# A change to a kernel

A Trainium2 kernel in raw Bass. Each change is traced through the code before it is run; then its result is given, and at the end why.

## The inputs

From the reference program:

~~~python
D_MODEL = 2048
BATCH = 1
SEQ = 256
DEPTH = 2
CHUNK = 64
Q_BLOCK = 128
N_A = DEPTH // 2
N_B = DEPTH - N_A
CONV_E = D_MODEL
CONV_WIDTH = 31
DIFF_HEADS = 8
DIFF_HEAD_DIM = 128
DIFF_QK = DIFF_HEADS * 2 * DIFF_HEAD_DIM
DIFF_V = DIFF_HEADS * 2 * DIFF_HEAD_DIM
EPS = 1e-6
DEPTH_2 = 1
SB_HEADS = 8
SB_HEAD_DIM = 128
SB_WIDTH = SB_HEADS * SB_HEAD_DIM
MLA_HEADS = 8
MLA_NOPE_DIM = 128
MLA_ROPE_DIM = 64
MLA_QK_DIM = MLA_NOPE_DIM + MLA_ROPE_DIM
MLA_V_DIM = 128
MLA_WIDTH = MLA_HEADS * MLA_V_DIM
Q_LORA_RANK = 512
KV_LORA_RANK = 256
ROPE_THETA = 10000.0
D_MIX = SB_WIDTH + MLA_WIDTH
IN_SPLITS = (SB_WIDTH, SB_WIDTH, SB_WIDTH, SB_WIDTH,
             Q_LORA_RANK, KV_LORA_RANK, MLA_ROPE_DIM, MLA_WIDTH)
D_IN = sum(IN_SPLITS)
_drawn_inputs = setup_inputs
def setup_inputs(seed=0):
    out = dict(first_inputs(seed))
    for name, value in second_inputs(seed + 1).items():
        if name != "x":
            out[name + "_2"] = value
    return out
def setup_inputs(seed=0):
    import zlib
    import numpy as np
    out = dict(_drawn_inputs(seed))
    spreads = {}
    factors = {'a_norm_g': 3.519,
     'a_ln_g': 4.238,
     'a_ln_b': 4.827,
     'kv_norm_g': 4.303,
     'k_norm_g': 5.376,
     'b_norm_g': 4.44,
     'b_q_norm_g': 5.962,
     'b_lambda': 4.225,
     'b_subln_g': 21.717,
     'q_norm_w_2': 30.462,
     'kv_norm_w_2': 19.667,
     'pre_norm_w_2': 2.962,
     'post_norm_w_2': 49.4}
    for name, (base, spread) in spreads.items():
        noise = np.random.default_rng([zlib.crc32(name.encode()), seed]).standard_normal(out[name].shape)
        drawn = base * np.exp(spread * noise) if base else spread * noise
        out[name] = __import__('jax').numpy.asarray(drawn.astype(out[name].dtype))
    for name, factor in factors.items():
        out[name] = (out[name] * factor).astype(out[name].dtype)
    return out
~~~

## The kernel

This version passes the check below. Parts that the changes do not touch are left out, as marked.

~~~python
import math
import numpy as np
import concourse.bass as bass
from concourse import mybir
from contextlib import ExitStack
F32 = mybir.dt.float32
F32R = mybir.dt.float32r
ACT = mybir.ActivationFunctionType
ALU = mybir.AluOpType
AX = mybir.AxisListType
P = 128
SEQ = 256
TT = SEQ // P
D = 2048
KT = D // P
NC = 512
TAPS = 31
PAD = TAPS - 1
EPS = 1e-6
DH = 128
ROT = 64
HEADS = 8
LAM_INIT = 0.8 - 0.6 * math.exp(-0.3 * (2 - 1))
MASKED = -2.0 ** 100
ROPE_THETA = 10000.0
UP = list(range(KT))
CHUNKS = []
for j in range(4):
    CHUNKS += [("a_w_in", j * NC, NC, UP, "A", 0), ("a_w_in", D + j * NC, NC, UP, "A", 0)]
CHUNKS += [("a_w_in", 2 * D + j * NC, NC, UP, "A", 0) for j in range(4)]
CHUNKS += [("a_w_out", j * NC, NC, UP, "B", 0) for j in range(4)]
CHUNKS += [("w_kv", j * NC, NC, UP, "A", 0) for j in range(8)]
CHUNKS += [("b_w_in", j * NC, NC, UP, "B", 0) for j in range(8)]
CHUNKS += [("b_w_out", j * NC, NC, UP, "A", 0) for j in range(4)]
IN2 = dict(sb_q=0, sb_k=1024, sb_v=2048, sb_gate=3072, c_q=4096, c_kv=4608, mla_gate=4928)
CHUNKS += [("w_in_2", IN2["c_q"], 512, UP, "B", 0), ("w_in_2", IN2["c_kv"], 320, UP, "B", 0)]
CHUNKS += [("w_q_up_2", DH, NC, UP[:4], "A", 0)]
CHUNKS += [("w_q_up_2", 4 * j * (DH + ROT), NC, UP[:4], "A", 0) for j in range(2)]
CHUNKS += [("w_kv_up_2", 4 * j * 2 * DH, NC, UP[:2], "A", 4) for j in range(2)]
CHUNKS += [("w_kv_up_2", 4 * j * 2 * DH + DH, NC, UP[:2], "A", 4) for j in range(2)]
for part in ("sb_q", "sb_k", "sb_v", "mla_gate", "sb_gate"):
    CHUNKS += [("w_in_2", IN2[part] + j * NC, NC, UP, "B", 0) for j in range(2)]
CHUNKS += [("w_out_2", j * NC, NC, UP[8:] + UP[:8], "A", 0) for j in range(4)]
C_Z, C_OUT, C_K, C_V, C_Q, C_ZB, C_OUTB = 8, 12, 16, 20, 24, 28, 32
C_CQ, C_CKV, C_QR, C_QN, C_KN, C_VN, C_SBQ, C_SBK, C_SBV, C_MG, C_SG, C_OUT2 = 36, 37, 38, 39, 41, 43, 45, 47, 49, 51, 53, 55
TURNED = set(range(C_QN, C_VN))
BY_HEADS = {C_QR: (DH + ROT, ROT)}
BY_HEADS.update({c: (DH + ROT, DH) for c in range(C_QN, C_KN)})
BY_HEADS.update({c: (2 * DH, DH) for c in range(C_KN, C_SBQ)})
NCH = len(CHUNKS)
SEVEN = [dict(c=C_V + 2, which="A", quads=(0, 2, 4, 6), kept=0), dict(c=C_Q, which="B", quads=(3, 5), kept=1),
         dict(c=C_OUT2 + 1, which="A", quads=(3, 5), kept=2)]
LATE = [dict(c=C_SBQ, which="B", quads=(2, 4, 6), col1=(2, 3), col2=(0, 1), more=(4, 5, 7), turned="qu1"),
        dict(c=C_SBK, which="B", quads=(2, 4, 6), col1=(4, 5), col2=(2, 3), more=(7, 0, 1), turned="sq1"),
        dict(c=C_SBV, which="B", quads=(2, 4, 6), col1=(0, 1), col2=(4, 5), more=(7, 2, 3), turned="sk1")]
RES = [dict(c=C_OUT + 2, which="B", quads=(3, 5))]
RES_PAIRS = max(len(g["quads"]) for g in RES)
LATE_BANKS = {}
for g in LATE:
    LATE_BANKS[g["c"]], LATE_BANKS[g["c"] + 1] = g["col1"], g["col2"]
LATE_SUMS = max(len(g["quads"]) for g in LATE)
LATE_PLAIN = 2 * min(len(g["quads"]) for g in LATE)
SIDE_BY_SIDE = RES + SEVEN[:2] + LATE + SEVEN[2:]
for g in SIDE_BY_SIDE:
    plain = [i for i in range(KT // 2) if i not in g["quads"]]
    order, tiles = [0] * KT, CHUNKS[g["c"]][3]
    for n, i in enumerate([*g["quads"], *plain]):
        order[2 * i:2 * i + 2] = tiles[2 * n:2 * n + 2]
    for c in (g["c"], g["c"] + 1):
        CHUNKS[c] = CHUNKS[c][:3] + (order,) + CHUNKS[c][4:]
IN_SEVEN = {c: n for n, g in enumerate(SEVEN) for c in (g["c"], g["c"] + 1)}
IN_RES = {c: n for n, g in enumerate(RES) for c in (g["c"], g["c"] + 1)}
IN_LATE = {c: n for n, g in enumerate(LATE) for c in (g["c"], g["c"] + 1)}
UNITS = [(c, i) for c in range(NCH) for i in range(len(CHUNKS[c][3]) // 2)]
for first in (C_OUT, C_OUTB):
    n = UNITS.index((first, 0))
    UNITS[n:n + 16] = [(first + c, 2 * g + i) for g in range(4) for c in range(2) for i in range(2)]
for g in SIDE_BY_SIDE:
    n = UNITS.index((g["c"], 0))
    at, to = g["quads"][0], g["quads"][-1] + 1
    UNITS[n:n + 16] = ([(g["c"] + c, i) for c in range(2) for i in range(at)]
                       + [(g["c"] + c, i) for i in range(at, to) for c in range(2)]
                       + [(g["c"] + c, i) for c in range(2) for i in range(to, 8)])
UNITS[0:8] = [(0, 0), (1, 0), (0, 1), (1, 1), (0, 2), (0, 3), (1, 2), (1, 3)]
UNITS[8:16] = [(c, i) for c in range(2) for i in range(4, 8)]
DONE = [max(u for u, (c, _) in enumerate(UNITS) if c == n) + 1 for n in range(NCH)]
JUST_DONE = {u: c for c, u in enumerate(DONE)}
FIRST = [next(u for u, (c, _) in enumerate(UNITS) if c == n) for n in range(NCH)] + [len(UNITS)]
NU = len(UNITS)
for g in SIDE_BY_SIDE:
    g["units"] = [UNITS.index((g["c"], i)) for i in g["quads"]]
SEVEN_AT = {u: n for n, u in enumerate(u for g in SIDE_BY_SIDE for u in g["units"])}
# ... lines 93 to 99 stand in the diff
KEEP_AT = [FIRST[C_V + 2] - 8, FIRST[C_Q] - 1]
LATE_ACTS_AT = [DONE[C_OUTB + 1] + at for at in (4, 5, 6)] + [DONE[C_OUTB + 3] + 5]
LATE_DIFF_AT = [[DONE[C_OUTB + 2] + at for at in (3, 4, 5, 7)], [DONE[C_OUTB + 3] + at for at in (3, 3, 4, 8)]]
HALF_SPLIT = {u + 1 for u in SEVEN_AT}
RAW, RAW_WIDE, PARTS = 4, 6, 3
WIDE_FROM, WIDE_TO = 0, 100
RAW_SLOT = [u % (RAW_WIDE if WIDE_FROM <= u < WIDE_TO else RAW) for u in range(NU)]
LOADS = [2 if c in BY_HEADS else 1 for c, _ in UNITS]
RAW_LOADED = [16 * sum(LOADS[v] for v in range(u + 1) if RAW_SLOT[v] == RAW_SLOT[u]) for u in range(NU)]
RAW_PREV = [max([v for v in range(max(0, u - 8), u) if RAW_SLOT[v] == RAW_SLOT[u]], default=None) for u in range(NU)]
AHEAD = PARTS - 1
LAST = FIRST[NCH - 1]
KEPT = [LAST + s for s in range(4, 8)]
PARTS_WIDE, WIDE_SPLIT = 5, range(15, 105)
PART_SLOT = [u % (PARTS_WIDE if u in WIDE_SPLIT else PARTS) for u in range(NU)]
PART_PREV = [max([v for v in range(max(0, u - 10), u) if PART_SLOT[v] == PART_SLOT[u]], default=None) for u in range(NU)]
SPLIT_AT = [v - AHEAD - min((max(v - WIDE_SPLIT[PARTS - 1], 0) + 1) // 2, PARTS_WIDE - PARTS) * (v in WIDE_SPLIT) for v in range(NU + PARTS_WIDE)]
def splits_at(u):
    if u > LAST:
        return {1: [LAST + 3, LAST + 4], 2: [LAST + 5, LAST + 6], 3: [LAST + 7]}.get(u - LAST, [])
    return [v for v in range(u + AHEAD, u + PARTS_WIDE) if SPLIT_AT[v] == u]
CONV_FROM = [19, 35, 51, 67]
POOL_FROM, POOL_TO = 18, 92
LO_BY_POOL = [POOL_FROM <= u < POOL_TO for u in range(NU)]
LO_READY = [("w_lo_pool" if LO_BY_POOL[u] else "w_lo_ready", LO_BY_POOL[:u + 1].count(LO_BY_POOL[u])) for u in range(NU)]
PAIRS, SUMS, ADDENDS = [6, 6, 6, 7], 5, 3
PAIR_FROM = [sum(PAIRS[:j]) for j in range(5)]
SOLO_TAPS, PAIR_TAPS = [], []
for n in PAIRS:
    paired = [1 + i * (TAPS - 1) // (2 * n) for i in range(2 * n)]
    SOLO_TAPS.append([tap for tap in range(TAPS) if tap not in paired])
    PAIR_TAPS.append(paired)
    assert len(SOLO_TAPS[-1]) + 2 * n == TAPS
CONV_TO = 92
ACT_LEAD, DVE_LEAD, PAIR_LAG = -15, 30, 5
PE_ROOM = {u: 27 + 9 * (u % 16 == 3) + 9 * (u in (40, 56, 72, 88)) for u in range(16, CONV_TO + 4)}
ACT_ELSE = {u: 10 + {0: 12, 4: 10, 8: 12}.get(u % 16, 0) for u in range(16, CONV_TO)}
DVE_ELSE = {u: (0 if LO_BY_POOL[u + AHEAD] else 12) + {0: 12, 9: 12}.get(u % 16, 0) for u in range(16, CONV_TO)}
CONV_OPS = {u: [] for u in range(CONV_FROM[0], CONV_TO)}
PAIRS_AT = {u: [] for u in range(CONV_FROM[0], CONV_TO)}
STATS_AT = []
def plan_convolution():
    act_at = dve_at = pe_at = 0
    made, halves, added, taken = [], 0, 0, [0] * 4
    for u in range(CONV_FROM[0], CONV_TO):
        pe_at += PE_ROOM[u]
        act_at, dve_at = act_at + ACT_ELSE[u], dve_at + DVE_ELSE[u]
        while len(made) < PAIR_FROM[4] and act_at < pe_at + ACT_LEAD:
            j = max(i for i in range(4) if PAIR_FROM[i] <= len(made))
            if u < CONV_FROM[j] or len(made) - added >= SUMS:
                break
            PAIRS_AT[u].append((j, len(made) - PAIR_FROM[j], halves % 2))
            halves += 1
            if halves % 2 == 0:
                made.append(u)
            act_at += 17
        act_at = max(act_at, pe_at - 12)
        while dve_at < pe_at + DVE_LEAD and added + sum(taken) < PAIR_FROM[4] + sum(len(t) for t in SOLO_TAPS):
            j = max(i for i in range(4) if PAIR_FROM[i] <= added)
            if j == len(STATS_AT) and added < len(made) and made[added] + PAIR_LAG <= u and taken[j]:
                CONV_OPS[u] += [(j, "add", added - PAIR_FROM[j], i) for i in (0, 2)]
                dve_at, added = dve_at + 12, added + 1
                continue
            j = len(STATS_AT)
            if u < CONV_FROM[j] or taken[j] == len(SOLO_TAPS[j]) - (added < PAIR_FROM[j + 1]):
                break
            kind = "first" if not taken[j] else "tap" if taken[j] + 1 < len(SOLO_TAPS[j]) else "last"
            CONV_OPS[u] += [(j, kind, SOLO_TAPS[j][taken[j]], k) for k in range(4)]
            dve_at, taken[j] = dve_at + 16, taken[j] + 1
            if taken[j] == len(SOLO_TAPS[j]):
                STATS_AT.append(u + (1 if j == 3 else 4))
        dve_at = max(dve_at, pe_at - 30)
    assert added == PAIR_FROM[4] and [len(t) for t in SOLO_TAPS] == taken, (added, taken)
plan_convolution()
MOMENTS_AT = STATS_AT[3]
# ... lines 175 to 189 left out
HG_AT = {"mg": [FIRST[C_MG + 1] + 5, FIRST[C_SG] + 5], "sg": [FIRST[C_SG + 1] + 5, FIRST[C_OUT2] + 4]}
# ... lines 191 to 215 left out
BY_DVE = set(range(C_SBQ, C_MG)) | set(range(C_OUT, C_V)) | set(range(C_Q, C_ZB)) | set(range(C_OUTB, C_CQ)) | set(range(C_OUT2, NCH))
# ... lines 217 to 246 left out
def hybrid_program(nc, t, out):
    with ExitStack() as ctx:
        def sb(name, shape, dt=F32):
            return ctx.enter_context(nc.sbuf_tensor(name, shape, dt))
        S = {n: ctx.enter_context(nc.semaphore(n)) for n in SEMS}
# ... lines 252 to 256 left out
        hi = {"B": sb("actB_hi", [P, KT, SEQ], F32R)}
        lo = {"B": sb("actB_lo", [P, KT, SEQ], F32R)}
        with nc.sbuf_tensor("room_a", [P, KT * SEQ], F32) as room_a:
            pass
        hi["A"] = sb("actA_hi", [P, KT, SEQ], F32R)
# ... lines 262 to 282 left out
        after = sb("after", [P, P], F32R)
# ... lines 284 to 295 left out
        aux = sb("aux", [P, 14592])
        PS = ctx.enter_context(nc.psum_tensor("PS", [P, 8, NC], F32))
        def view(at, *shape):
            n = int(np.prod(shape))
            a = aux[:, at:at + n]
# ... lines 301 to 316 left out
        H8 = HEADS * SEQ
        qn_t, kn_t, qr_t = view(0, HEADS, SEQ), view(H8, HEADS, SEQ), view(2 * H8, HEADS, SEQ)
        v_mla, sq_t, sk_t = view(3 * H8, TT, HEADS * DH), view(4 * H8, HEADS, SEQ), view(5 * H8, HEADS, SEQ)
        v_sb, kr_t = view(6 * H8, TT, HEADS * DH), view(7 * H8, SEQ)
        yw = view(0, TT, D)
        post_gain = aux[:, 2 * H8:3 * H8]
# ... lines 323 to 349 left out
        def rows_of(room, at, step, n, w):
            return room[:, at:at + n * step].rearrange("p (a b) -> p a b", a=n)[:, :, 0:w]
# ... lines 352 to 356 left out
        def d_v(room, h):
            return room[:, 2 * KT * SEQ:3 * KT * SEQ].rearrange("p (t n) -> p t n", t=TT)[:, :, 256 * h:256 * h + 256]
# ... lines 359 to 361 left out
        def act_hi(which, k):
            return hi[which][:, k, :]
# ... lines 364 to 368 left out
        def split_slot(u):
            w = CHUNKS[UNITS[u][0]][2]
            if u in KEPT:
                m = KEPT.index(u)
                return (hi["B"].rearrange("p k s -> p (k s)")[:, 2 * w * m:2 * w * (m + 1)],
# ... lines 374 to 380 left out
        def seven_acts(n):
            return aux[:, KT * SEQ:KT * SEQ + 512 * n].rearrange("p (k t n) -> p k t n", k=2 * n, t=TT)
        def seven_acts_hi(n):
            return aux_r[:, KT * SEQ:KT * SEQ + 512 * n].rearrange("p (m q n) -> p m q n", m=4, q=n)
        def seven_sums(room, n):
            return room[:, KT * SEQ + 2048:KT * SEQ + 2048 + 512 * n].rearrange("p (m q n) -> p m q n", m=4, q=n)
        def flat_a(part):
            return part["A"].rearrange("p k s -> p (k s)")
        def res_sums(room, at):
            return room[:, at:at + 512 * RES_PAIRS].rearrange("p (m q n) -> p m q n", m=4, q=RES_PAIRS)
        def res_join(i):
            return aux[:, i * NC:(i + 1) * NC]
        def flat_b(part):
            return part["B"].rearrange("p k s -> p (k s)")
# ... lines 395 to 397 left out
        def late_diffs(lo_part):
            at, n = 4 * NC + 512 * LATE_SUMS, (12 - LATE_PLAIN) * P
            return [aux_r[:, 6 * H8 + lo_part * n:6 * H8 + (lo_part + 1) * n],
                    flat_a(lo if lo_part else hi)[:, at:at + 4 * P]]
# ... lines 402 to 412 left out
        def sum_room(n, half, all_r):
            g = BY_PARTS[n]
            if n >= OUT_FROM:
                at = (3, 6)[(n - OUT_FROM) % 2] * H8 + half * 2 * NC
                return (aux_r if all_r else aux)[:, at:at + 2 * NC]
            if n >= LATE_FROM:
                if (n - LATE_FROM) % 2 == 0:
                    return (flat_a(hi) if all_r else room_a)[:, half * 2 * NC:(half + 1) * 2 * NC]
                at = (1 + half) * H8 if g["c"] == C_SBV else 5 * H8 + half * 2 * NC
                return (aux_r if all_r else aux)[:, at:at + 2 * NC]
            if n % 2:
                return (aux_r if all_r else aux)[:, (3 * KT * SEQ + half * 2 * NC):(3 * KT * SEQ + (half + 1) * 2 * NC)]
            if g["c"] in IN_RES:
                return (aux_r if all_r else aux)[:, half * 2 * NC:(half + 1) * 2 * NC]
            if g["c"] >= C_Q:
                room = hi["A"].rearrange("p k s -> p (k s)") if all_r else room_a
                return room[:, half * 2 * NC:(half + 1) * 2 * NC]
            return (aux_r if all_r else aux)[:, 2 * KT * SEQ:3 * KT * SEQ].rearrange("p (t n) -> p t n", t=TT)\
# ... lines 431 to 435 left out
        def sum_pair_hi(n, half):
            if n >= OUT_FROM and (n - OUT_FROM) % 2 == 0:
                return aux_r[:, 5 * H8 + half * 2 * NC:5 * H8 + (half + 1) * 2 * NC]
# ... lines 439 to 443 left out
        def out_sums(room):
            return room[:, 0:512 * OUT_PAIRS].rearrange("p (m q n) -> p m q n", m=4, q=OUT_PAIRS)
        def joined(c, tok):
            if c >= C_OUT2:
                return yw[:, tok, (c - C_OUT2) * NC:(c - C_OUT2 + 1) * NC]
# ... lines 449 to 566 left out
        def _(act):
# ... lines 568 to 579 left out
            def split(u):
# ... lines 581 to 587 left out
                if u in KEPT:
                    chunk_done(act, C_OUT2 + 2)
# ... lines 590 to 678 left out
            for u, (c, s) in enumerate(UNITS):
# ... lines 680 to 735 left out
                if u == LATE_ACTS_AT[3] - 2:
                    act.wait_ge(S["late_acts"], 1)
                    chunk_done(act, C_CQ - 1)
                    nc.scalar.activation(flat_a(hi)[:, 4 * NC:4 * NC + 512 * LATE_SUMS],
                                         aux[:, 5 * H8:5 * H8 + 512 * LATE_SUMS], ACT.Copy)\
                        .then_inc(S["late_acts_hi"], 1)
                for i in range(2):
                    if u == LATE_DIFF_AT[i][2] + 1:
                        act.wait_ge(S["late_diff"], i + 1)
                        part = late_diffs(0)[i]
                        nc.scalar.activation(part, aux[:, 4 * H8:4 * H8 + part.shape[-1]], ACT.Copy)\
                            .then_inc(S["late_diff_hi"], 1)
                for n, m in enumerate(KEEP_PAIRS):
                    if u == KEEP_AT[n] + 3:
                        act.wait_ge(S["sevens_acts"], n + 1)
                        nc.scalar.activation(seven_acts_hi(m), seven_sums(aux, m), ACT.Copy)\
                            .then_inc(S["sevens_acts_hi"], 1)
                for n, g in enumerate(SEVEN):
                    if u == DONE[g["c"] + 1] + 1 and g["c"] < C_Q:
                        act.wait_ge(S["sevens_joined"], joins(g["c"] + 1))
                        for tok in range(TT):
                            at = (g["c"] - C_V) * NC
                            a = vals[:, tok, at:at + 2 * NC]
                            nc.scalar.activation(a, a, ACT.Copy, scale=r_x1[:, tok:tok + 1])\
                                .then_inc(S["chunk_read_act"], 1)
                if u in SQUARES_AT:
                    tok = SQUARES_AT.index(u)
                    if tok == 0:
                        act.wait_ge(S["x_rows_loaded"], 16 * len(ROWS_LOAD_AT))
                        act.wait_ge(S["lo_ready"], LO_NO["x7"] + 1)
                    nc.scalar.activation(conv[:, 8 * tok:8 * tok + 8, :].rearrange("p a b -> p (a b)"),
                                         x_res[:, tok, :], ACT.Square,
                                         accum_out=root["x"]["ss"][:, tok:tok + 1])\
                        .then_inc(S["x_squared"], 1)
                if u == SQUARES_AT[1]:
                    guess("x")
                if u == SQUARES_AT[1] + 1:
                    want(SIGMOID)
                if u == ROPE_AT + 3:
                    want(EXP_LN)
                    act.wait_ge(S["lam_in"], 1)
                    nc.scalar.activation(lam_exps, lam_sums, ACT.Exp).then_inc(S["lam_exp"], 1)
                    act.wait_ge(S["angle_ready"], 1)
                    nc.scalar.activation(rope[:, 2, :, :], rope[:, 0, :, :], ACT.Sin)
                    nc.scalar.activation(rope[:, 3, :, :], rope[:, 0, :, :], ACT.Sin, scale=0.5)\
                        .then_inc(S["sines_ready"], 1)
                    table[0] = None
                done = JUST_DONE.get(u, C_Z)
                if done < C_Z and done % 2 == 0:
                    j = done // 2
                    act.wait_ge(S["x_scale_ready"], 1)
                    if j:
                        act.wait_ge(S["y_ready"], j)
                    evacuate(done, stage_at(0), ACT.Copy, r_x)
                if done < C_Z and done % 2:
                    j = done // 2
                    if j:
                        transposed(act, f"y{j - 1}")
                    ins = evacuate(done, lambda tok: chunk_bank(done, tok), ACT.Sigmoid, r_x, last=False)
                    ins.then_inc(S["sig_ready"], 1)
                if s == 3 and 2 <= c <= C_Z and c % 2 == 0:
                    j = c // 2 - 1
                    copy_pairs(f"y{j}", lambda i: y_pad[:, 4 * j + 2 * i:4 * j + 2 * i + 2, PAD:PAD + SEQ], 1.0)
                if u == MOMENTS_AT - 2:
                    want(EXP_LN)
                if u == MOMENTS_AT:
                    guess("ln")
                    want(SILU)
                if u == MOMENTS_AT + 2:
                    act.wait_ge(S["moments_full"], 1)
                    nc.scalar.activation(moments.rearrange("p a b -> p (a b)"), PS[:, 6, :], ACT.Copy)\
                        .then_inc(S["moments_ready"], 1)
                if u - 1 in NORM_AT:
                    j = NORM_AT.index(u - 1)
                    want(SILU)
                    act.wait_ge(S["normed"], j + 1)
                    for k in range(4 * j, 4 * j + 4):
                        ins = nc.scalar.activation(conv[:, k, :], conv[:, k, :], ACT.Silu,
                                                   scale=gain("a_ln_g", k), bias=gain("a_ln_b", k))
                    ins.then_inc(S["silu_ready"], 1)
                if u in Z_EVAC_AT:
                    j = Z_EVAC_AT.index(u)
                    if j == 0:
                        act.wait_ge(S["y_ready"], 4)
                    if j == 1:
                        transposed(act, "y3")
                    if j == 2:
                        act.wait_ge(S["conv_ready"], 3)
                    evacuate(C_Z + j, z_stage(j), ACT.Silu, r_x)
                if u - 1 in Z_AT:
                    j = Z_AT.index(u - 1)
                    for i in range(2):
                        act.wait_ge(S["t_multiplied"], MUL_NO[f"z{j}"] * 2 + i + 1)
# ... lines 829 to 838 stand in the diff
                    nc.scalar.activation(res_sums(aux_r, 8704), res_sums(aux, 10752), ACT.Copy)\
                        .then_inc(S["res_acts_hi"], 1)
                if u in W_AT:
                    j = W_AT.index(u)
                    transposed(act, f"w{j}")
                    for i in range(2):
                        ins = nc.scalar.activation(x1_t[:, 4 * j + 2 * i:4 * j + 2 * i + 2, :], bank_pair(i),
                                                   ACT.Copy)
                    ins.then_inc(S["x1_kept"], 1)
                    hi_parts(f"w{j}", "A", 4 * j, "kv_norm_g")
                if u == FIRST[C_K] + 2:
                    act.wait_ge(S["x1_ready"], 4)
                    squares_of_rows("x1", 0)
                if u == FIRST[C_K] + 5:
                    squares_of_rows("x1", 1)
                if u == FIRST[C_K] + 6:
                    guess("x1")
                if s == 4 and C_K <= c < C_V:
                    j = c - C_K
                    act.wait_ge(S["x1_kept"], j + 1)
                    for k in range(4 * j, 4 * j + 4):
                        ins = nc.scalar.activation(act_hi("B", k), x1_t[:, k, :], ACT.Copy,
                                                   scale=gain("b_norm_g", k))
                        if k % 2:
                            ins.then_inc(S["t_hi_ready"], 1)
                if u == KEEP_AT[0] - 1:
                    act.wait_ge(S["lo_ready"], LO_NO["b1"] + 1)
                    for k in range(2 * KEEP_PAIRS[0]):
                        ins = nc.scalar.activation(x1_t[:, k, :], x1_t[:, k, :], ACT.Copy, scale=gain("kv_norm_g", k))
                    ins.then_inc(S["sevens_whole"], 1)
                for m, c0, j, dst, scale in ([("k", C_K, j, k_t, 1.0) for j in range(4)]
                                             + [("q", C_Q, j, q_t, qk_gain) for j in range(4)]):
                    if u == STAGED[m, j][0]:
                        source_done(act, c0 + j)
                        if j >= 2:
                            transposed(act, f"{m}{j - 2}")
                        elif m == "k" and j == 0:
                            transposed(act, "z3")
                            act.wait_ge(S["x1_scale_ready"], 1)
                        elif m == "q":
                            transposed(act, f"k{j + 2}")
                        for tok in range(TT):
                            ins = nc.scalar.activation(stage[:, j % 2, tok, :], chunk_source(c0 + j, tok),
                                                       ACT.Square, scale=r_x1[:, tok:tok + 1])
                        ins.then_inc(S["sumsq_ready"], 1)
                    if u == STAGED[m, j][1]:
                        guess(f"{m}{j}")
                    if u == STAGED[m, j][2]:
                        copy_pairs(f"{m}{j}", lambda i: dst[:, 4 * j + 2 * i:4 * j + 2 * i + 2, :], scale)
                if s == 0 and C_V < c <= C_V + 4 and c - 1 not in IN_SEVEN:
                    j = c - C_V - 1
                    evacuate(c - 1, lambda tok: vals[:, tok, j * NC:(j + 1) * NC], ACT.Copy, r_x1)
                h, b = divmod(u - DIFF_FROM, DIFF_STEP)
                if 0 <= h < HEADS:
                    if b == 1:
                        want(EXP_LN)
                        act.wait_ge(S["d_negmax"], h + 1)
                        for m in range(2):
                            for tok, (f, e) in enumerate(((0, 128), (128, 384))):
                                i = 2 * m + tok
                                ins = nc.scalar.activation(work[:, m, f:e], PS[:, 6 + m, f:e], ACT.Exp,
                                                           bias=neg_max[:, i:i + 1],
                                                           accum_out=sums[:, i:i + 1])
                        ins.then_inc(S["d_exp"], 1)
                h, b = divmod(u - DIFF_FROM + 3, DIFF_STEP)
                if 0 <= h < HEADS and b == 0:
                    if h >= 2:
                        act.wait_ge(S["d_out"], h - 1)
                    nc.scalar.activation(d_v_hi(h), d_v(aux, h), ACT.Copy).then_inc(S["d_v_hi"], 1)
                h, b = divmod(u - DIFF_FROM - DIFF_STEP, DIFF_STEP)
                if 0 <= h < HEADS and b == 0:
                    act.wait_ge(S["on_ready"], h + 1)
                    for tok in range(TT):
                        ins = nc.scalar.activation(o_squares, heads_out[:, h % 4, tok, :],
                                                   ACT.Square, accum_out=root[f"o{h}"]["ss"][:, tok:tok + 1])
# ... lines 914 to 1026 left out
                for m, c0, k0 in (("mg", C_MG, 8), ("sg", C_SG, 0)):
# ... lines 1028 to 1032 left out
                    if u in HG_AT[m]:
                        j = HG_AT[m].index(u)
                        gated = qn_t if m == "mg" else sq_t
                        for i in range(2):
                            act.wait_ge(S["t_multiplied"], MUL_NO[f"{m}{j}"] * 2 + i + 1)
                            nc.scalar.activation(hi["A"][:, k0 + 4 * j + 2 * i:k0 + 4 * j + 2 * i + 2, :],
                                                 gated[:, 4 * j + 2 * i:4 * j + 2 * i + 2, :], ACT.Copy)\
                                .then_inc(S["t_hi_ready"], 1)
                if C_OUT2 <= JUST_DONE.get(u, 0) < NCH - 1:
                    source_done(act, JUST_DONE[u])
                    squares_of_output(JUST_DONE[u], JUST_DONE[u] - C_OUT2)
# ... lines 1044 to 1066 left out
        def _(dve):
# ... lines 1068 to 1117 left out
                n = SEVEN_AT[u]
                dve.wait_ge(S["sums_hi"], 2 * n + half + 1)
                V.tensor_tensor(sum_pair_lo(n, half), sum_pair(n, half),
                                sum_pair_hi(n, half).bitcast(F32), ALU.subtract).then_inc(S["sums_lo"], 1)
            def seven_of_acts(n, step):
                m, which = KEEP_PAIRS[n], "AB"[n]
                a, sums_of = seven_acts(m), seven_sums(aux, m)
                a11, a12, a21, a22 = a[:, 0::2, 0, :], a[:, 1::2, 0, :], a[:, 0::2, 1, :], a[:, 1::2, 1, :]
                s1, s2, s3, s4 = (sums_of[:, i, :, :] for i in range(4))
                if step == 0 and n:
                    V.tensor_tensor(a.rearrange("p k t n -> p k (t n)"), hi[which][:, 0:2 * m, :].bitcast(F32),
                                    lo[which][:, 0:2 * m, :].bitcast(F32), ALU.add).then_inc(S["sevens_whole"], 1)
                if step == 1:
                    dve.wait_ge(S["sevens_whole"], n + 1)
                    link(V.tensor_tensor(s1, a21, a22, ALU.add))
                    V.tensor_tensor(s3, a11, a21, ALU.subtract)
                if step == 2:
                    link(V.tensor_tensor(s2, s1, a11, ALU.subtract))
                    V.tensor_tensor(s4, a12, s2, ALU.subtract).then_inc(S["sevens_acts"], 1)
                if step == 4:
                    dve.wait_ge(S["sevens_acts_hi"], n + 1)
                    V.tensor_tensor(seven_sums(aux_r, m), sums_of, seven_acts_hi(m).bitcast(F32), ALU.subtract)\
                        .then_inc(S["sevens_acts_lo"], 1)
            def join_sevens(n, g, part):
                c11, c12, _, c22 = (joined(g["c"] + half, tok) for tok in range(TT) for half in range(2))
                if part == 0:
                    dve.wait_ge(S["sevens_first"], n + 1)
                    link(V.tensor_tensor(c12, PS[:, 5, :], c11, ALU.add))
                    note(V.tensor_tensor(c22, PS[:, 6, :], c12, ALU.add))
                else:
                    dve.wait_ge(S["dve_chain"], n_chain[0])
                    note(V.tensor_tensor(c22, PS[:, 7, :], c22, ALU.add))
                    note(V.tensor_tensor(c12, PS[:, 7, :], c12, ALU.add))
            def finish_sevens(c):
                chunk_done(dve, c)
                dve.wait_ge(S["dve_chain"], n_chain[0])
                first = c == SEVEN[IN_SEVEN[c]]["c"]
                for tok in range(TT):
                    ins = V.tensor_tensor(joined(c, tok), chunk_bank(c, tok), joined(c + 1 if first and tok else c, tok),
                                          ALU.add)
                ins.then_inc(S["sevens_joined"], 1)
            def res_acts(step):
                a11, a12, a21, a22 = (conv[:, half:2 * RES_PAIRS:2, tok * P:(tok + 1) * P]
                                      for tok in range(TT) for half in range(2))
                sums_of = res_sums(aux, 10752)
                s1, s2, s3, s4 = (sums_of[:, i, :, :] for i in range(4))
                if step == 0:
                    dve.wait_ge(S["units_done"], WIDE_SPLIT[-1] + 1)
                    dve.wait_ge(S["lo_ready"], LO_NO["z1"] + 1)
                    link(V.tensor_tensor(s1, a21, a22, ALU.add))
                    V.tensor_tensor(s3, a11, a21, ALU.subtract)
                if step == 1:
                    link(V.tensor_tensor(s2, s1, a11, ALU.subtract))
                    V.tensor_tensor(s4, a12, s2, ALU.subtract).then_inc(S["res_acts"], 1)
                if step == 2:
                    dve.wait_ge(S["res_acts_hi"], 1)
                    V.tensor_tensor(res_sums(aux_r, 10752), sums_of, res_sums(aux_r, 8704).bitcast(F32), ALU.subtract)\
                        .then_inc(S["res_acts_lo"], 1)
            def res_of(c, tok):
                j = (c - C_OUT) % 4
                return x_res[:, tok, j * NC:(j + 1) * NC]
            def join_res(n, g, part):
                c = g["c"]
                if part == 0:
                    dve.wait_ge(S["res_first"], n + 1)
                    note(V.tensor_tensor(res_of(c, 0), res_join(0), res_of(c, 0), ALU.add))
                    link(V.tensor_tensor(res_join(1), PS[:, 5, :], res_join(0), ALU.add))
                    link(V.tensor_tensor(res_join(2), PS[:, 6, :], res_join(1), ALU.add))
                    note(V.tensor_tensor(res_of(c, 1), res_join(2), res_of(c, 1), ALU.add))
                else:
                    dve.wait_ge(S["dve_chain"], n_chain[0])
                    for tok in range(TT):
                        note(V.tensor_tensor(res_of(c + 1, tok), res_join(1 + tok), res_of(c + 1, tok), ALU.add))
                    dve.wait_ge(S["dve_chain"], n_chain[0])
                    for tok in range(TT):
# ... lines 1193 to 1202 stand in the diff
                    dve.wait_ge(S["m_out"], HEADS)
                    link(V.tensor_tensor(room.rearrange("p (k s) -> p k s", s=SEQ),
                                         hi["A"][:, 8:8 + 2 * OUT_PAIRS, :].bitcast(F32),
                                         lo["A"][:, 8:8 + 2 * OUT_PAIRS, :].bitcast(F32), ALU.add))
                if step == 1:
                    link(V.tensor_tensor(s1, a21, a22, ALU.add))
                    V.tensor_tensor(s3, a11, a21, ALU.subtract)
                if step == 2:
                    link(V.tensor_tensor(s2, s1, a11, ALU.subtract))
                    V.tensor_tensor(s4, a12, s2, ALU.subtract).then_inc(S["out_acts"], 1)
                if step == 3:
                    dve.wait_ge(S["out_acts_hi"], 1)
                    V.tensor_tensor(out_sums(flat_b(lo)), sums_of, out_sums(flat_b(hi)).bitcast(F32), ALU.subtract)\
                        .then_inc(S["out_acts_lo"], 1)
            def late_acts(step):
                n = 128 * LATE_SUMS
                a = aux[:, 4 * H8:4 * H8 + 4 * n].rearrange("p (k t n) -> p k t n", t=TT, n=P)
                a11, a12, a21, a22 = a[:, 0::2, 0, :], a[:, 1::2, 0, :], a[:, 0::2, 1, :], a[:, 1::2, 1, :]
                sums_of = aux[:, 5 * H8:5 * H8 + 4 * n]
                s1, s2, s3, s4 = (sums_of[:, i * n:(i + 1) * n].rearrange("p (q n) -> p q n", n=P) for i in range(4))
                if step == 0:
                    dve.wait_ge(S["lo_ready"], LO_NO["v1"] + 1)
                    dve.wait_ge(S["on_ready"], HEADS)
                    link(V.tensor_tensor(aux[:, 4 * H8:4 * H8 + 4 * n].rearrange("p (k s) -> p k s", s=SEQ),
                                         hi["B"][:, 0:2 * LATE_SUMS, :].bitcast(F32),
                                         lo["B"][:, 0:2 * LATE_SUMS, :].bitcast(F32), ALU.add))
                if step == 1:
                    link(V.tensor_tensor(s1, a21, a22, ALU.add))
                    V.tensor_tensor(s3, a11, a21, ALU.subtract)
                if step == 2:
                    link(V.tensor_tensor(s2, s1, a11, ALU.subtract))
                    V.tensor_tensor(s4, a12, s2, ALU.subtract).then_inc(S["late_acts"], 1)
                if step == 3:
                    dve.wait_ge(S["late_acts_hi"], 1)
                    V.tensor_tensor(flat_a(lo)[:, 4 * NC:4 * NC + 4 * n], sums_of,
                                    flat_a(hi)[:, 4 * NC:4 * NC + 4 * n].bitcast(F32), ALU.subtract)\
                        .then_inc(S["late_acts_lo"], 1)
            def late_differences(i, step):
                k0, k1 = (12, KT) if i else (LATE_PLAIN, 12)
                d, rest = (aux[:, at:at + P * (k1 - k0)].rearrange("p (k n) -> p k n", n=P) for at in (4 * H8, 0))
                if step < 2:
                    part = (lo if step else hi)["B"][:, k0:k1, :].bitcast(F32)
                    dve.wait_ge(S["lo_ready"], LO_NO["v3" if i else "v2"] + 1)
                    link(V.tensor_tensor(rest if step else d, part[:, :, 0:P], part[:, :, P:SEQ], ALU.subtract))
                if step == 2:
                    V.tensor_tensor(d, d, rest, ALU.add).then_inc(S["late_diff"], 1)
                if step == 3:
                    dve.wait_ge(S["late_diff_hi"], i + 1)
                    part, part_hi = (late_diffs(n)[i] for n in (1, 0))
                    V.tensor_tensor(part, aux[:, 4 * H8:4 * H8 + P * (k1 - k0)], part_hi.bitcast(F32), ALU.subtract)\
                        .then_inc(S["late_diff_lo"], 1)
            def join_late(n, g):
                r0, r1 = (r_x2[:, tok:tok + 1] for tok in range(TT))
                j00, j01, j10, j11 = (late_join(g, half, tok) for half in range(2) for tok in range(TT))
                _, second, third = (PS[:, bank, :] for bank in g["more"])
                dve.wait_ge(S["late_first"], n + 1)
                note(V.scalar_tensor_tensor(j10, second, r0, j00, ALU.mult, ALU.add))
                link(V.scalar_tensor_tensor(j01, second, r1, j01, ALU.mult, ALU.add))
                V.scalar_tensor_tensor(j11, third, r1, j01, ALU.mult, ALU.add).then_inc(S["late_joined"], 1)
            def finish_late(g, half):
                r0, r1 = (r_x2[:, tok:tok + 1] for tok in range(TT))
                j00, _, j10, j11 = (late_join(g, i, tok) for i in range(2) for tok in range(TT))
                first, second = (PS[:, bank, :] for bank in g["col2" if half else "col1"])
                chunk_done(dve, g["c"] + (1 if half or g["c"] == C_SBV else 0))
                dve.wait_ge(S["dve_chain"], n_chain[0])
                dve.wait_ge(S["late_joined"], LATE.index(g) + 1)
                if half == 0:
                    V.scalar_tensor_tensor(late_out(g, 0, 0), first, r0, j00, ALU.mult, ALU.add)
                    ins = V.scalar_tensor_tensor(late_out(g, 0, 1), second, r1, j11, ALU.mult, ALU.add)
                else:
                    link(V.scalar_tensor_tensor(j10, second, r0, j10, ALU.mult, ALU.add))
                    V.scalar_tensor_tensor(late_out(g, 1, 0), first, r0, j10, ALU.mult, ALU.add)
                    ins = V.scalar_tensor_tensor(late_out(g, 1, 1), second, r1, j11, ALU.mult, ALU.add)
                ins.then_inc(S["late_done"], 1)
            n_hi = [0]
# ... lines 1278 to 1280 left out
            def lo_parts(which, k0, g, tiles=range(4), done="lo_ready", src=None):
                src = src or (lambda i: bank_pair(i // 2)[:, i % 2, :])
                for i in tiles:
                    if i % 2 == 0 or len(tiles) == 1:
                        hi_bank()
                    ins = V.scalar_tensor_tensor(lo[which][:, k0 + i, :], src(i), g(i),
                                                 hi[which][:, k0 + i, :].bitcast(F32), ALU.mult, ALU.subtract)
                ins.then_inc(S[done], 1)
            def gated_parts(name, src, k_src, which, k0, gate_ready):
# ... lines 1290 to 1294 left out
                for i in range(2):
                    hi_bank()
                    ins = V.tensor_tensor(lo[which][:, k0 + 2 * i:k0 + 2 * i + 2, :],
                                          src[:, k_src + 2 * i:k_src + 2 * i + 2, :],
                                          hi[which][:, k0 + 2 * i:k0 + 2 * i + 2, :].bitcast(F32), ALU.subtract)
# ... lines 1300 to 1359 left out
            V.tensor_scalar(hi["A"][:, 0, :], x_t[:, 0, :], gain("a_norm_g", 0), None, ALU.mult)\
                .then_inc(S["x_first_hi"], 1)
            dve.wait_ge(S["x_first_hi"], 1)
            V.scalar_tensor_tensor(lo["A"][:, 0, :], x_t[:, 0, :], gain("a_norm_g", 0),
                                   hi["A"][:, 0, :].bitcast(F32), ALU.mult, ALU.subtract).then_inc(S["x_first_lo"], 1)
# ... lines 1365 to 1446 left out
            for u, (c, s) in enumerate(UNITS):
# ... lines 1448 to 1528 left out
                for step, at in enumerate(OUT_ACTS_AT):
# ... lines 1530 to 1608 left out
                if u - 1 in Z_AT:
                    j = Z_AT.index(u - 1)
                    for i in range(2):
                        hi_bank()
                        at = slice(4 * j + 2 * i, 4 * j + 2 * i + 2)
                        ins = V.tensor_tensor(lo["B"][:, at, :], conv[:, at, :], hi["B"][:, at, :].bitcast(F32),
# ... lines 1615 to 1634 left out
                if 0 <= h < HEADS and b == 0:
                    dve.wait_ge(S["d_v_hi"], h + 1)
                    V.tensor_tensor(d_v(aux_r, h), d_v(aux, h), d_v_hi(h).bitcast(F32), ALU.subtract)\
# ... lines 1638 to 1707 left out
                if u == LAST + 2:
                    dve.wait_ge(S["y_squared"], 6)
                    sums_of = y_sums[:, :].rearrange("p (t j) -> p t j", t=TT)[:, :, 0:3]
                    link(V.tensor_reduce(partial, sums_of, AX.X, ALU.add))
                    link(V.tensor_scalar(mean_so_far, partial, 1.0 / D, EPS, ALU.mult, ALU.add))
                    V.tensor_scalar(half_mean, mean_so_far, -0.5, None, ALU.mult).then_inc(S["post_partial"], 1)
                for c1 in range(C_OUT2, NCH - 1):
                    if u == DONE[c1] + (1 if c1 in IN_SEVEN else 0):
                        scale_output(nc, S, dve, c1, c1 - C_OUT2, chunk_source, yw, post_gain)
# ... lines 1717 to 1740 left out
        def _(pe):
# ... lines 1742 to 1775 left out
            for c in range(NCH):
                for k in range(KT):
# ... lines 1778 to 1792 left out
                    elif c >= C_OUT2:
# ... lines 1794 to 1796 left out
            def products(u, toks=range(TT)):
# ... lines 1798 to 1824 left out
                for kk in range(2):
                    k = k_first + kts[2 * i + kk]
                    for tok in toks:
                        ah = hi[which][:, k, tok * P:(tok + 1) * P]
# ... lines 1829 to 1839 left out
            def seven_products(u):
# ... lines 1841 to 1850 left out
                def act_parts(kk, tok):
                    k = kts[2 * i + kk]
                    return [part[which][:, k, tok * P:(tok + 1) * P] for part in (hi, lo)]
                def act_sums(m):
                    if g["c"] > C_OUT2:
                        return [out_sums(flat_b(part))[:, m - 1, q, :] for part in (hi, lo)]
                    if res:
                        return [res_sums(aux_r, at)[:, m - 1, q, :] for at in (8704, 10752)]
                    if late:
                        return [late_sums(part)[:, m - 1, q, :] for part in (hi, lo)]
# ... lines 1861 to 1876 left out
                if not second:
# ... lines 1878 to 1885 left out
                    elif opens and g["c"] > C_OUT2:
# ... lines 1887 to 1915 left out
            def turned_products(u):
# ... lines 1917 to 1923 left out
                for kk in range(2):
                    k = k_first + kts[2 * i + kk]
                    first, last = i == 0 and kk == 0, i == len(kts) // 2 - 1 and kk == 1
                    for h in range(4):
                        bank = chunk_bank(c, h // 2)[:, h % 2 * SEQ:(h % 2 + 1) * SEQ]
                        wh_h, wl_h = (part[:, kk, h * DH:(h + 1) * DH] for part in (wh, wl))
                        T.matmul(bank, wh_h, hi[which][:, k, :], start=first and h % 2 == 0, stop=False)
                        T.matmul(bank, wh_h, lo[which][:, k, :], start=False, stop=False)
                        ins = T.matmul(bank, wl_h, hi[which][:, k, :], start=False, stop=last and h % 2 == 1)
                ins.then_inc(S["units_done"], 1)
            def first_products(u):
                c, i = UNITS[u]
                wh, wl = w_view(w_hi, u, NC), w_view(w_lo, u, NC)
                for kk in range(2):
                    k = 2 * i + kk
                    ah = [hi["A"][:, k, tok * P:(tok + 1) * P] for tok in range(TT)]
# ... lines 1940 to 2147 left out
def dve_reads(c):
# ... lines 2149 to 2152 left out
    if c >= C_OUT2:
        return "y_scaled", c - C_OUT2 + 1
# ... lines 2155 to 2194 left out
~~~

## The check

Each version is built for the chip and then run in the instruction-level simulator with its race detector on. The run must end, and the outputs must be finite and agree with the reference within bounds. A version can fail by a data race, a semaphore race, a deadlock, NaN or inf, wrong values, a read of memory that it has not written, or a refusal by the build. The simulator fills memory that was never written with NaN and refuses most reads of bytes that still belong to an earlier tile.

## Change 1, to the kernel above

~~~diff
--- before.py
+++ after.py
@@ -93,7 +93,7 @@
 BY_PARTS = [g for g in SIDE_BY_SIDE for _ in g["quads"]]
 LATE_FROM = BY_PARTS.index(LATE[0])
 OUT_FROM, OUT_PAIRS = BY_PARTS.index(SEVEN[2]), len(SEVEN[2]["quads"])
-OUT_ACTS_AT = [FIRST[C_OUT2] + at for at in (-3, -2, -1, 3)]
+OUT_ACTS_AT = [FIRST[C_OUT2] + at for at in (7, 8, 9, 11)]
 W_AT = [DONE[C_OUT + j] + 2 for j in range(3)] + [max(DONE[C_OUT + 3] + 2, DONE[C_OUT + 2] + 4)]
 RES_ACTS_AT = [FIRST[RES[0]["c"]] - at for at in (6, 5, 2)]
 KEEP_PAIRS = [max(len(g["quads"]) for g in SEVEN if g["kept"] == n) for n in range(2)]
@@ -829,10 +829,10 @@
                         ins = nc.scalar.activation(hi["B"][:, 4 * j + 2 * i:4 * j + 2 * i + 2, :],
                                                    conv[:, 4 * j + 2 * i:4 * j + 2 * i + 2, :], ACT.Copy)
                         ins.then_inc(S["t_hi_ready"], 1)
-                if u == OUT_ACTS_AT[3] - 2:
+                if u == OUT_ACTS_AT[3] - 1:
                     act.wait_ge(S["out_acts"], 1)
                     chunk_done(act, C_OUT2 - 1)
-                    nc.scalar.activation(out_sums(flat_b(hi)), out_sums(aux[:, H8:2 * H8]), ACT.Copy)\
+                    nc.scalar.activation(out_sums(flat_b(hi)), out_sums(aux[:, 4 * H8:5 * H8]), ACT.Copy)\
                         .then_inc(S["out_acts_hi"], 1)
                 if u == RES_ACTS_AT[1] + 1:
                     act.wait_ge(S["res_acts"], 1)
@@ -1193,10 +1193,10 @@
                         note(V.tensor_tensor(res_of(c + 1, tok), PS[:, 7, :], res_of(c + 1, tok), ALU.add))
             def out_acts(step):
                 n = 128 * OUT_PAIRS
-                room = aux[:, 3 * H8:3 * H8 + 4 * n]
+                room = aux[:, 5 * H8:5 * H8 + 4 * n]
                 a = room.rearrange("p (k t n) -> p k t n", t=TT, n=P)
                 a11, a12, a21, a22 = a[:, 0::2, 0, :], a[:, 1::2, 0, :], a[:, 0::2, 1, :], a[:, 1::2, 1, :]
-                sums_of = out_sums(aux[:, H8:2 * H8])
+                sums_of = out_sums(aux[:, 4 * H8:5 * H8])
                 s1, s2, s3, s4 = (sums_of[:, i, :, :] for i in range(4))
                 if step == 0:
                     dve.wait_ge(S["lo_ready"], LO_NO["mg1"] + 1)
~~~

### Trace

1. Hunks in order.
 - Hunk 1: `OUT_ACTS_AT` moves from F-3, F-2, F-1, F+3 to F+7, F+8, F+9, F+11, with F = `FIRST[C_OUT2]`.
 - Hunk 2: the ACT copy trigger becomes `OUT_ACTS_AT[3] - 1`, so it moves from F+1 to F+10. Its source moves from `H8` to `4 * H8`.
 - Hunk 3: `room` moves from 3*H8 to 5*H8, and `sums_of` moves from H8 to 4*H8. The semaphores `out_acts`, `out_acts_hi` and `out_acts_lo` keep their counts.

2. Sizes. H8 = 8*256 = 2048 and `OUT_PAIRS` = 2, so n = 256 and 4n = 1024. Room is aux[10240:11264] and the sums are aux[8192:9216]. aux holds 14592 words, so both fit. `room` is rearranged to 4 k by 256 and is written from hi/lo A tiles 8..11, with the same shapes as before. The ACT source equals the DVE destination.

3. When does PE first need the sums? SEVEN[2] has c = C_OUT2+1 = 56 and quads (3, 5). Its 16 units start at F+8: (56,0..2) at F+8..10, (57,0..2) at F+11..13, then (56,3) at F+14, (57,3) at F+15, (56,5) at F+18. Step 3 at F+11 comes before F+14.

4. Could the handshake block? DVE step 2 at F+9 increments `out_acts`. ACT at F+10 waits for 1 and for `chunk_done(act, C_OUT2 - 1)`, a chunk that ends before unit F. DVE at F+11 waits for `out_acts_hi` 1. Splits run about two units ahead, so ACT stopping in F+10 needs DVE only through F+9. DVE's F+9 work would have to need an ACT result made after the F+10 copy to close a cycle, and no printed line asks for that.

5. Old contents of 4*H8: `sq_t`. The sums cover heads 0..3 and the gated copy reads `gated[:, 4 * j + 2 * i:...]`. `HG_AT["sg"]` is [FIRST[C_SG+1]+5, F+4]. Group 0 (heads 0..3) is read long before F+8. Group 1 reads 4*H8+1024 upward, which is disjoint. In `gated_parts` DVE reads the source after `hi_bank()`, so it has observed ACT's copy of group 0 before it overwrites.

6. Old contents of 5*H8: `sk_t`. Step 0 still waits for `LO_NO["mg1"]` and for `m_out`, which names the MLA heads. Is the stick-breaking attention finished? ACT's copy at F+4 waits for `t_multiplied` of sg1, which gates heads 4..7. DVE's lo part for sg1 waits for that hi copy and falls near F+5. Head outputs need their scores, and the scores need the keys. DVE at F+7 is therefore behind the last use of the keys by this chain. The attention body and the exact lo trigger are left out.

7. Does the old H8 location matter? `yw` is aux[0:4096] and `scale_output` for chunk 55 runs at F+8. Sums left at H8 would now collide with it; the new place at 8192 does not. `post_gain` at 4096..6143 is disjoint too.

8. Weight pair sums. `sum_room` gives 3*H8 for the first pair and 6*H8 for the second, disjoint from both new ranges. `sum_pair_hi` for the even pair is aux_r at 5*H8, which is the room. The first pair belongs to unit F+14, with its split near F+12. If ACT writes it there, it has passed the F+10 wait on `out_acts`, whose increment sits on the last reader, `V.tensor_tensor(s4, a12, s2, ...)`. The s3 reader is earlier on VectorE, whose queue is strict FIFO, and a linked s2 stands between them.

9. The odd pair's hi place is left out; it may be 4*H8. Its unit is F+18, split near F+16. DVE's read of `sums_of` ends at F+11 with `out_acts_lo`, which PE needs for F+14, and part-slot reuse makes later splits wait for PE. The printed lines point to order there.

10. Destination `flat_b(hi)` and `flat_b(lo)`, words 0..1023. Chunk 54, the last user of B, is waited for on ACT, and DVE inherits that through `out_acts_hi`. The KEPT weights later reuse hi B behind `chunk_done(act, C_OUT2 + 2)`, after chunk 57 and hence after the seven products of 56/57.

11. Sources `hi["A"][:, 8:12]` and its lo: written for mg0, with `LO_NO["mg1"]` still waited for. No printed line overwrites them before the end; the F+4 copy writes tiles 4..7.

12. `squares_of_output` for chunk 55 runs on ACT near F+8 and needs a scratch destination that is left out. A scratch inside 4*H8 or 5*H8 would race with the new sums. This cannot be settled from the printed lines.

13. Weighing. No certain fault appears. The riskiest new access is the step 0 write over `sk_t` with only `LO_NO["mg1"]` and `m_out` named. The sg1 wait on `t_multiplied` ahead of DVE's own sg1 lo part closes it. A data race through unseen scratch is the leftover risk. The forecast is a pass.

Verdict before the run: it passes the check (chance of passing: 77 in 100).

### Result

The version passed the check. It also gave the right result on a Trainium2 chip.

## Why change 1 passed

A near version failed with a data race:

~~~text
RaceCondition: Single-core race (core 0)
READ(aux) without proper synchronization with prior op WRITE(aux) which is DVE instruction #1406, but this READ is only synchronized with DVE instructions through #1403.
Prior Instruction I-6468 : DVE TensorTensor wait:S[y_squared]>=2 out=[dt.float32@aux_set+2048:[[14592, 128], [1, 512]]] in=[dt.float32@PS_set+1536:[[4096, 128], [1, 512]], dt.float32@aux_set+4096:[[14592, 128], [1, 512]]] op=AluOpType.mult  update:S[y_scaled]++1
[cut]
~~~

From that version to this one:

~~~diff
--- before.py
+++ after.py
@@ -833,5 +833,5 @@
                     act.wait_ge(S["out_acts"], 1)
                     chunk_done(act, C_OUT2 - 1)
-                    nc.scalar.activation(out_sums(flat_b(hi)), out_sums(aux[:, H8:2 * H8]), ACT.Copy)\
+                    nc.scalar.activation(out_sums(flat_b(hi)), out_sums(aux[:, 4 * H8:5 * H8]), ACT.Copy)\
                         .then_inc(S["out_acts_hi"], 1)
                 if u == RES_ACTS_AT[1] + 1:
@@ -1194,8 +1194,8 @@
             def out_acts(step):
                 n = 128 * OUT_PAIRS
-                room = aux[:, 3 * H8:3 * H8 + 4 * n]
+                room = aux[:, 5 * H8:5 * H8 + 4 * n]
                 a = room.rearrange("p (k t n) -> p k t n", t=TT, n=P)
                 a11, a12, a21, a22 = a[:, 0::2, 0, :], a[:, 1::2, 0, :], a[:, 0::2, 1, :], a[:, 1::2, 1, :]
-                sums_of = out_sums(aux[:, H8:2 * H8])
+                sums_of = out_sums(aux[:, 4 * H8:5 * H8])
                 s1, s2, s3, s4 = (sums_of[:, i, :, :] for i in range(4))
                 if step == 0:
~~~

The easiest place to break is the scratch for `out_acts`, because its work moves to F+7..F+11, with F = `FIRST[C_OUT2]`. `scale_output` for chunk 55 runs at F+8 and writes `yw`, which is aux[0:4096].

In the near version the sums stay at `aux[:, H8:2 * H8]`, words 2048..3071. The message names a write of 512 words at aux+2048, `y_scaled` 1, and a read of aux synchronized only through DVE #1403, not #1406. The reader is not named. It is likely the step 2 read of s1 (words 2048..2303) at F+9. The ACT copy at F+10 fits less well, because its wait on `out_acts` is met by an s4 issued after that write. The s1 that step 1 made at F+8 would be overwritten by the output before step 2 reads it. Before the change the sums were read by F+3, ahead of that write.

The line `sums_of = out_sums(aux[:, 4 * H8:5 * H8])` puts them at 8192..9215, outside `yw`, and the ACT source moves with it. `room` goes to 10240..11263, clear of the first weight pair's room at 3*H8. Its overlap with that pair's hi place at 5*H8 comes after ACT's wait on `out_acts`.

The deciding rule comes from the code's address map and from the message: storage whose use is moved later must not overlap what is written between its own filling and its last read.

The trace in hindsight. The forecast was right. Step 7 decided it: sums left at H8 would meet the `scale_output` write of chunk 55 at F+8, the write that the near version's message names. Step 13 ranked the `sk_t` overwrite as the riskiest access, and step 6 rested on left-out attention code and an estimated F+5. Steps 9 and 12 also rested on left-out lines: the odd pair's hi place and the scratch of `squares_of_output`. The pass settles all three for the checker, and the chip run gave the right result.

To carry over. When scratch work is moved later in a kernel that reuses one buffer by offset, list every write scheduled in the new interval and compare its word range with both the scratch and its source. Here `yw` begins to fill at F+8.
